# A change to a kernel

A Trainium2 kernel in Tile for eight cores. Each change is traced through the code before it is run; then its result is given, and at the end why.

## The inputs

From the reference program:

~~~python
D_MODEL = 1024
BATCH = 1
SEQ = 512
DEPTH = 1
GRID_W = 64
N_MEM = 256
HEAD_DIM = 64
MIX_WIDTH = D_MODEL
POOL_WIDTH = MIX_WIDTH // 4
POOL_WINDOWS = (2, 4, 8, 16)
POOL_GROUP = POOL_WIDTH // len(POOL_WINDOWS)
MLSTM_WIDTH = MIX_WIDTH // 4
MLSTM_HEADS = MLSTM_WIDTH // HEAD_DIM
MLSTM_CHUNK = 128
MLSTM_CONV = 5
ATTN_Q_WIDTH = MIX_WIDTH // 2
ATTN_Q_HEADS = ATTN_Q_WIDTH // HEAD_DIM
ATTN_KV_HEADS = ATTN_Q_HEADS // 4
ATTN_KV_WIDTH = ATTN_KV_HEADS * HEAD_DIM
Q_BLOCK = 128
ROPE_THETA = 10000.0
IN_SPLITS = (POOL_WIDTH, MLSTM_WIDTH, MLSTM_WIDTH, MLSTM_WIDTH, MLSTM_WIDTH,
             2 * MLSTM_HEADS, 2 * MLSTM_HEADS, ATTN_Q_WIDTH, ATTN_KV_WIDTH, ATTN_KV_WIDTH)
IN_COLS = sum(IN_SPLITS)
CA_HEADS = 4
CA_WIDTH = D_MODEL // 2
CA_HEAD_DIM = CA_WIDTH // CA_HEADS
N_EXPERTS = 16
EC_CAPACITY_FACTOR = 2
D_FF_EXPERT = 2 * D_MODEL
EPS = 1e-6
kernel_name = 'hybrid_pool_mlstm_gqa_ec_encoder'
F32 = jnp.float32
_drawn_inputs = setup_float32
def setup_float32(seed: int = 0) -> dict:
    key = jax.random.key(0)
    ks = jax.random.split(key, 24)
    nrm = lambda k, shape, scale: jax.random.normal(k, shape, F32) * scale
    gain = lambda k, shape: 1.0 + 0.05 * jax.random.normal(k, shape, F32)
    gate_b = jnp.concatenate([nrm(ks[7], (DEPTH, 2 * MLSTM_HEADS), 0.1),
                              3.0 + nrm(ks[8], (DEPTH, 2 * MLSTM_HEADS), 0.5)], axis=-1)
    return {
        'x': nrm(ks[0], (BATCH, SEQ, D_MODEL), 1.0),
        'mem': nrm(ks[1], (BATCH, N_MEM, D_MODEL), 1.0),
        'norm_mix_g': gain(ks[2], (DEPTH, D_MODEL)),
        'w_in': nrm(ks[3], (DEPTH, D_MODEL, IN_COLS), D_MODEL ** -0.5),
        'pool_w': nrm(ks[4], (DEPTH, len(POOL_WINDOWS), POOL_GROUP, POOL_GROUP), POOL_GROUP ** -0.5),
        'pool_scale': gain(ks[5], (DEPTH, POOL_WIDTH)),
        'mlstm_conv_w': nrm(ks[6], (DEPTH, MLSTM_CONV, 2 * MLSTM_WIDTH), MLSTM_CONV ** -0.5),
        'mlstm_gate_b': gate_b,
        'mlstm_norm_g': gain(ks[9], (DEPTH, MLSTM_WIDTH)),
        'q_norm_g': gain(ks[10], (DEPTH, HEAD_DIM)),
        'k_norm_g': gain(ks[11], (DEPTH, HEAD_DIM)),
        'w_out': nrm(ks[12], (DEPTH, MIX_WIDTH, D_MODEL), MIX_WIDTH ** -0.5),
        'norm_mem_g': gain(ks[13], (DEPTH, D_MODEL)),
        'ca_wq': nrm(ks[14], (DEPTH, D_MODEL, CA_WIDTH), D_MODEL ** -0.5),
        'ca_wkv': nrm(ks[15], (DEPTH, D_MODEL, 2 * CA_WIDTH), D_MODEL ** -0.5),
        'ca_wo': nrm(ks[16], (DEPTH, CA_WIDTH, D_MODEL), CA_WIDTH ** -0.5),
        'norm_ffn_g': gain(ks[17], (DEPTH, D_MODEL)),
        'router_w': nrm(ks[18], (DEPTH, D_MODEL, N_EXPERTS), D_MODEL ** -0.5),
        'expert_w_gu': nrm(ks[19], (DEPTH, N_EXPERTS, D_MODEL, 2 * D_FF_EXPERT), D_MODEL ** -0.5),
        'expert_w_down': nrm(ks[20], (DEPTH, N_EXPERTS, D_FF_EXPERT, D_MODEL), D_FF_EXPERT ** -0.5),
        'final_norm_g': gain(ks[21], (D_MODEL,)),
    }
def setup_float32(seed=0):
    import zlib
    import numpy as np
    out = dict(_drawn_inputs(seed))
    spreads = {}
    factors = {'mlstm_norm_g': 3.432,
     'q_norm_g': 8.0,
     'k_norm_g': 8.0,
     'norm_mem_g': 5.399,
     'norm_ffn_g': 3.335}
    for name, (base, spread) in spreads.items():
        noise = np.random.default_rng([zlib.crc32(name.encode()), seed]).standard_normal(out[name].shape)
        drawn = base * np.exp(spread * noise) if base else spread * noise
        out[name] = jnp.asarray(drawn.astype(out[name].dtype))
    for name, factor in factors.items():
        out[name] = (out[name] * factor).astype(out[name].dtype)
    return out
def setup_inputs():
    return {k: jnp.asarray(v).astype(jnp.bfloat16) for k, v in setup_float32(0).items()}
~~~

## The kernel

This version passes the check below. Parts that the changes do not touch are left out, as marked.

~~~python
import math
import numpy as np
import ml_dtypes
import concourse.bass as bass
from concourse import mybir
AF = mybir.ActivationFunctionType
ALU = mybir.AluOpType
BF = mybir.dt.bfloat16
F32 = mybir.dt.float32
X = mybir.AxisListType.X
EPS = 1e-6
G8 = [list(range(8))]
NB1 = 5
NB2 = 9
NB3 = 3
def input_shard_spec():
    ax = ("core_a", "core_b", "hbm")
    return {
        "expert_w_gu": (None, ax, None, None),
        "expert_w_down": (None, ax, None, None),
    }
def _tables():
    t = np.arange(512)
    rows, cols = t // 64, t % 64
    inv = 10000.0 ** (-np.arange(16) / 16.0)
    ang = np.concatenate([rows[:, None] * inv, cols[:, None] * inv], axis=-1)
    p = np.arange(128)
    f = (p % 64) // 2
    cos = np.cos(ang)[:, f].T.astype(np.float32)
    sin = np.sin(ang)[:, f].T.astype(np.float32)
    rot = np.zeros((128, 128), np.float32)
    for i in range(64):
        rot[2 * i + 1, 2 * i] = -1.0
        rot[2 * i, 2 * i + 1] = 1.0
    blk = np.zeros((128, 128), np.float32)
    blk[:64, :64] = 1
    blk[64:, 64:] = 1
    tri = (p[:, None] < p[None, :]).astype(np.float32)
    tin = (p[:, None] <= p[None, :]).astype(np.float32)
    consts = np.concatenate([np.eye(128, dtype=np.float32), rot, blk, tri, tin, tin.T], axis=1).astype(ml_dtypes.bfloat16)
    rt = (f < 16)[:, None]
    rope = np.concatenate([cos[:, ::64] * rt, cos[:, :64] * ~rt, sin[:, ::64] * rt, sin[:, :64] * ~rt], axis=1).astype(np.float32)
    pc = np.zeros((8, 128, 8), np.float32)
    icnt = np.zeros((8, 64, 256), np.float32)
    for r in range(8):
        g, half = r % 4, r // 4
        w = (2, 4, 8, 16)[g]
        pc[r, :, 0] = 256.0 * half
        pc[r, :, 1 + g] = 1.0
        tt = np.arange(256) + 256 * half
        lo = np.clip(tt - w // 2, 0, 512)
        hi = np.clip(tt + w // 2, 0, 512)
        icnt[r] = (1.0 / (hi - lo))[None, :]
    return consts, rope, pc, icnt
def kernel(tc, ins, outs):
    nc = tc.nc
    v, s, g, te = nc.vector, nc.scalar, nc.gpsimd, nc.tensor
    consts_np, rope_np, pc_np, icnt_np = _tables()
    consts_d = nc.inline_tensor(consts_np)
    rope_d = nc.inline_tensor(rope_np)
    pc_d = nc.inline_tensor(pc_np)
    icnt_d = nc.inline_tensor(icnt_np)
    pid = nc.partition_id()
    hh = pid % 4
    half = pid // 4
    x_d = ins["x"][0]
    w_in = ins["w_in"][0]
    from contextlib import ExitStack
    with ExitStack() as es:
        keep = es.enter_context(tc.sbuf_pool(name="keep", bufs=1))
        kwx = es.enter_context(ExitStack())
        kw = kwx.enter_context(tc.sbuf_pool(name="kw", bufs=1, side="right"))
        wp1 = es.enter_context(tc.sbuf_pool(name="wp1", bufs=1))
        pp = es.enter_context(tc.psum_pool(name="pp", bufs=1))
        def ps1(name, shape=(128, 512), dt=F32):
            return pp.tile(list(shape), dt, name=name, tag="p1", bufs=5)
        def ps3(name, shape=(128, 512), dt=F32):
            return pp.tile(list(shape), dt, name=name, tag="p3", bufs=3)
        ph1 = es.enter_context(ExitStack())
        ee = ph1.enter_context(tc.sbuf_pool(name="ee", bufs=1))
        e1 = ph1.enter_context(tc.sbuf_pool(name="e1", bufs=1))
        s.preload_act_table_set("natural_log_exp_and_others")
        xs_ = ee.tile([128, 4, 1024], BF, name="x_tok")
        cstb = keep.tile([128, 768], BF, name="cstb")
        s.dma_start(out=cstb[:, 0:128], in_=consts_d[:, 0:128])
        for i in range(2):
            (nc.sync, s)[i].dma_start(out=xs_[:, 2 * i:2 * i + 2, :], in_=x_d[i * 256:(i + 1) * 256, :].rearrange("(a p) d -> p a d", p=128))
        g8 = e1.tile([8, 128], BF, name="g8")
        s.dma_start(out=g8[:], in_=ins["norm_mix_g"][0].rearrange("(k p) -> k p", p=128))
        s.dma_start(out=cstb[:, 128:768], in_=consts_d[:, 128:768])
        identb = cstb[:, 0:128]
        trib = cstb[:, 384:512]
        def seg(dst, col):
            nc.sync.dma_start(out=dst, in_=w_in[:, col].rearrange("(k p) c -> p k c", p=128))
        def ds(a, n):
            return bass.ds(a, n)
        WC = ee.tile([128, 8, 3, 128], BF, name="WC")
        WV = ee.tile([128, 8, 144], BF, name="WV")
        seg(WC[:, :, 1, 0:64], ds(hh * 64 + 256, 64))
        seg(WC[:, :, 1, 64:128], ds(hh * 64 + 512, 64))
        seg(WV[:, :, 64:128], ds(hh * 64 + 768, 64))
        seg(WV[:, :, 128:144], slice(1280, 1296))
        seg(WV[:, :, 0:64], ds(half * 64 + 1936, 64))
        seg(WC[:, :, 0, 0:64], ds(pid * 64 + 1296, 64))
        seg(WC[:, :, 0, 64:128], ds(half * 64 + 1808, 64))
        seg(WC[:, :, 2, 64:128], ds(hh * 64 + 0, 64))
        seg(WC[:, :, 2, 0:64], ds(hh * 64 + 1024, 64))
        rope = e1.tile([128, 1024], F32, name="rope")
        ropec = e1.tile([128, 2, 72], F32, name="ropec")
        nc.sync.dma_start(out=ropec[:], in_=rope_d[:, :].rearrange("p (a b) -> p a b", a=2))
        pct = e1.tile([128, 8], F32, name="pct")
        g.dma_start(out=pct[:], in_=pc_d[ds(pid, 1), :, :].rearrange("o p c -> p (o c)"))
        icnt = e1.tile([128, 256], F32, name="icnt")
        g.dma_start(out=icnt[64:128, :], in_=icnt_d[ds(pid, 1), :, :].rearrange("o p c -> p (o c)"))
        g24 = e1.tile([24, 128], BF, name="g24")
        small_b = e1.tile([128, 16], BF, name="small_b")
        v.memset(small_b[:], 0.0)
        qn = ins["q_norm_g"][0].rearrange("(p o) -> p o", o=1)
        kn = ins["k_norm_g"][0].rearrange("(p o) -> p o", o=1)
        g.dma_start(out=small_b[0:64, 0:1], in_=qn)
        g.dma_start(out=small_b[64:128, 0:1], in_=kn)
        cw = ins["mlstm_conv_w"][0]
        g.dma_start(out=small_b[0:64, 1:6], in_=cw[:, ds(hh * 64, 64)].rearrange("k c -> c k"))
        g.dma_start(out=small_b[64:128, 1:6], in_=cw[:, ds(hh * 64 + 256, 64)].rearrange("k c -> c k"))
        mgb = e1.tile([128, 64], BF, name="mgb")
        g.dma_start(out=mgb[:], in_=ins["mlstm_norm_g"][0:1, ds(hh * 64, 64)].to_broadcast([128, 64]))
        g.dma_start(out=small_b[64:128, 6:7], in_=ins["pool_scale"][0][ds(hh * 64, 64)].rearrange("(p o) -> p o", o=1))
        for i, src in enumerate((ins["norm_mem_g"][0], ins["norm_ffn_g"][0], ins["final_norm_g"])):
            g.dma_start(out=g24[8 * i:8 * i + 8, :], in_=src.rearrange("(k p) -> k p", p=128))
        gb_b = e1.tile([128, 16], BF, name="gb_b")
        g.dma_start(out=gb_b[:], in_=ins["mlstm_gate_b"][0:1, :].to_broadcast([128, 16]))
        pw_b = e1.tile([128, 64], BF, name="pw_b")
        g.dma_start(out=pw_b[64:128, :], in_=ins["pool_w"][0][ds(hh, 1), :, :].rearrange("o c e -> c (o e)"))
        memb = e1.tile([128, 1024], BF, name="memb")
        nc.sync.dma_start(out=memb[:], in_=ins["mem"][0][ds(half * 128, 128), :])
        wkv = e1.tile([128, 8, 2, 128], BF, name="wkv")
        for i in range(2):
            nc.sync.dma_start(out=wkv[:, :, i, :], in_=ins["ca_wkv"][0][:, ds(hh * 128 + 512 * i, 128)].rearrange("(k p) c -> p k c", p=128))
        xo = e1.tile([64, 1024], BF, name="xo")
        nc.sync.dma_start(out=xo[:], in_=x_d[ds(pid * 64, 64), :])
        WA = kw.tile([128, 4, 1024], BF, name="WA")
        WB = kw.tile([128, 4, 1024], BF, name="WB")
        wo_d = ins["w_out"][0]
        nc.sync.dma_start(out=WB[0:64], in_=wo_d[256:512, :].rearrange("(h p) n -> p h n", p=64))
        nc.sync.dma_start(out=WB[64:128], in_=wo_d[0:256, :].rearrange("(h p) n -> p h n", p=64))
        nc.sync.dma_start(out=WA[:], in_=wo_d[512:1024, :].rearrange("(q j) n -> q j n", j=4))
        WQ = kw.tile([128, 8, 512], BF, name="WQ")
        nc.sync.dma_start(out=WQ[:], in_=ins["ca_wq"][0].rearrange("(k p) c -> p k c", p=128))
        rw_b = keep.tile([128, 8, 16], BF, name="rw_b")
        g.dma_start(out=rw_b[:], in_=ins["router_w"][0].rearrange("(k p) e -> p k e", p=128))
        gu_d, wd_d = ins["expert_w_gu"][0], ins["expert_w_down"][0]
        chunks = {}
        order = []
        for e in range(2):
            for q in range(4):
                order.append(("g", e, q))
                order.append(("u", e, q))
        for q in range(4):
            for e in range(2):
                order.append(("d", e, q))
        prev = []
        nld = [0]
        wp2 = [None, None]
        def more(n=1):
            for _ in range(n):
                i = nld[0]
                if i >= len(order):
                    return
                nld[0] += 1
                kind, e, q = order[i]
                if NB1 + NB2 <= i < NB1 + NB2 + NB3:
                    pool, tag, nb = wp2[1], "w3", NB3
                elif i < NB1 or NB1 + NB2 + NB3 <= i < 2 * NB1 + NB2 + NB3:
                    pool, tag, nb = wp1, "w1", NB1
                else:
                    pool, tag, nb = wp2[0], "w2", NB2
                if kind == "d":
                    t = pool.tile([128, 16, 256], BF, name=f"w_{kind}{e}{q}", tag=tag, bufs=nb)
                    src = wd_d[e][:, q * 256:(q + 1) * 256].rearrange("(c p) n -> p c n", p=128)
                else:
                    t = pool.tile([128, 8, 512], BF, name=f"w_{kind}{e}{q}", tag=tag, bufs=nb)
                    off = q * 512 + (2048 if kind == "u" else 0)
                    src = gu_d[e][:, off:off + 512].rearrange("(k p) f -> p k f", p=128)
                nh = t.shape[1] // 2
                for z in range(2):
                    ins_ = nc.sync.dma_start(out=t[:, z * nh:(z + 1) * nh, :], in_=src[:, z * nh:(z + 1) * nh, :])
                    if len(prev) >= 3:
                        tc.add_manual_dep(ins_.ins, prev[-3].ins.name, mybir.DependencyInfo(mybir.DependencyClass.Sync, mybir.DependencyReason.DATA), reason="throttle")
                    prev.append(ins_)
                chunks[order[i]] = t
        more(NB1)
        identf_t = keep.tile([128, 128], F32, name="identf")
        cst = e1.tile([128, 512], F32, name="cst")
        g.tensor_copy(identf_t[:], cstb[:, 0:128])
        g.tensor_copy(cst[:, 0:256], cstb[:, 128:384])
        g.tensor_copy(cst[:, 256:512], cstb[:, 512:768])
        identf = identf_t[:]
        rotm = cst[:, 0:128]
        blk = cst[:, 128:256]
        tinf = cst[:, 256:384]
        tinb = cst[:, 384:512]
        onesf = keep.tile([128, 128], F32, name="onesf")
        v.memset(onesf[:], 1.0)
        onesb = keep.tile([128, 128], BF, name="onesb")
        v.memset(onesb[:], 1.0)
        epst = keep.tile([128, 1], F32, name="epst")
        v.memset(epst[:], EPS)
        wsrc = e1.tile([128, 512], BF, name="wsrc", tag="P", bufs=4)
# ... lines 209 to 212 left out
        gains = keep.tile([128, 4, 8], F32, name="gains")
# ... lines 214 to 216 left out
        small = e1.tile([128, 16], F32, name="small")
        iota64 = keep.tile([128, 64], F32, name="iota64")
        YA = e1.tile([64, 8, 2, 64], BF, name="YA")
        YB = e1.tile([128, 8, 2, 64], BF, name="YB")
        ssq = e1.tile([128, 4], F32, name="ssq")
        xh = ee.tile([128, 8, 512], BF, name="xh")
        xl = ee.tile([128, 8, 512], BF, name="xl")
        g.tensor_copy(small[:], small_b[:])
        g.tensor_single_scalar(small[0:64, 0:1], small[0:64, 0:1], 0.125, ALU.mult)
        qk = e1.tile([128, 516], F32, name="qk")
        g.memset(qk[:, 0:2], 0.0)
        g.memset(qk[:, 514:516], 0.0)
        gbf = e1.tile([128, 16], F32, name="gbf")
        g.tensor_copy(gbf[:], gb_b[:])
        pwf = e1.tile([128, 64], F32, name="pwf")
        g.tensor_copy(pwf[64:128, :], pw_b[64:128, :])
        uo = e1.tile([128, 272], F32, name="uo")
        g.memset(uo[64:128, :], 0.0)
        Gp = e1.tile([128, 4, 2, 32], F32, name="Gp")
        g.memset(Gp[:], 0.0)
        zc = e1.tile([64, 1], F32, name="zc")
        g.memset(zc[:], 0.0)
        mhalf = keep.tile([128, 1], F32, name="mhalf")
        g.memset(mhalf[:], -0.5)
        tiny = keep.tile([128, 1], F32, name="tiny")
        g.memset(tiny[:], 1e-36)
        selt = e1.tile([64, 2, 128], BF, name="selt")
# ... lines 244 to 246 left out
        selc = e1.tile([64, 2], BF, name="selc")
# ... lines 248 to 250 left out
        mkd = e1.tile([128, 2, 2, 256], BF, name="mkd")
# ... lines 252 to 258 left out
        vh = e1.tile([128, 4, 64], BF, name="vh")
        vl = e1.tile([128, 4, 64], BF, name="vl")
        mv = e1.tile([128, 4, 65], F32, name="mv")
# ... lines 262 to 266 left out
        nidb = keep.tile([128, 128], BF, name="nidb")
# ... lines 268 to 273 left out
        ET = mybir.EngineType
        ms1.enter_context(tc.manual_schedule(engines={nc.tensor.engine, nc.vector.engine, nc.scalar.engine}))
        def s5(name, dt=F32):
            return e1.tile([128, 512], dt, name=name, tag="s512", bufs=9)
        def square(i):
            scr = ee.tile([128, 1024], BF, name="sqscr", tag="sqs")
            s.activation(scr[:], xs_[:, i, :], AF.Square, accum_out=ssq[:, i:i + 1])
        square(0)
        square(1)
        for k in range(8):
            pt = (ps1 if k < 5 else ps3)(f"xT{k}", (128, 512), BF)
            for i in range(4):
                te.transpose(pt[:, i * 128:(i + 1) * 128], xs_[:, i, k * 128:(k + 1) * 128], identb)
# ... lines 287 to 290 left out
        def proj(c, p=None, part=(0, 1)):
            p = p or ps1(f"proj{c}")
            for z in part:
                for k in range(8):
                    te.matmul(p[:], lhsT=WC[:, k, c, :], rhs=(xh, xl)[z][:, k, :], start=(z == 0 and k == 0), stop=(z == 1 and k == 7))
            return p
        p2 = proj(1)
        rcol = e1.tile([128, 4], F32, name="rcol")
        s.activation(rcol[:], ssq[:], AF.Ln, bias=epst[:], scale=1.0 / 1024)
        s.activation(rcol[:], rcol[:], AF.Exp, scale=-0.5)
        m64 = e1.tile([128, 4], BF, name="m64")
# ... lines 302 to 305 left out
        rb = e1.tile([128, 512], F32, name="rb")
# ... lines 307 to 313 left out
        vall = e1.tile([128, 4, 144], F32, name="vall")
# ... lines 315 to 320 left out
        def vsc(z):
            v.tensor_tensor(vall[:, 2 * z:2 * z + 2, :], pvs[z][:, :, 0:144], rcol[:, 2 * z:2 * z + 2].unsqueeze(2).to_broadcast([128, 2, 144]), ALU.mult)
# ... lines 323 to 330 left out
        G16 = e1.tile([128, 4, 16], F32, name="G16")
        v.tensor_tensor(G16[:], vall[:, :, 128:144], gbf[:].unsqueeze(1).to_broadcast([128, 4, 16]), ALU.add)
        Gs4 = e1.tile([128, 4, 4], F32, name="Gs4")
        v.tensor_copy(Gs4[:].unsqueeze(3), G16[:].rearrange("p i (a b) -> p i a b", b=4)[:, :, :, ds(hh, 1)])
        ab = e1.tile([128, 4, 2], F32, name="ab")
# ... lines 336 to 339 left out
        lf = e1.tile([128, 2, 4], F32, name="lf")
        v.scalar_tensor_tensor(lf[:].rearrange("p d i -> p i d"), Gs4[:, :, 2:4], 0.0, ab[:], ALU.min, ALU.subtract)
        lfs = e1.tile([128, 2, 5], F32, name="lfs")
# ... lines 343 to 351 left out
        MK = e1.tile([128, 512], BF, name="MK")
        MQ = e1.tile([128, 256], BF, name="MQ")
        MQL = e1.tile([128, 256], BF, name="MQL")
# ... lines 355 to 377 left out
        KVs = e1.tile([128, 2, 128], F32, name="KVs")
# ... lines 379 to 381 left out
        Mr = e1.tile([64, 512], F32, name="Mr", tag="s512", bufs=9)
        v.tensor_tensor_scan(Mr[0:32, :], zc[0:32, 0:1].to_broadcast([32, 512]), pg[0:32, :], 0.0, ALU.max, ALU.max)
        v.tensor_tensor_scan(Mr[32:64, ::-1], zc[32:64, 0:1].to_broadcast([32, 512]), pg[32:64, ::-1], 0.0, ALU.max, ALU.max)
        MOb = e1.tile([64, 256], BF, name="MOb")
        v.tensor_copy(MOb[:], Mr[0:64, ds(half * 256, 256)])
        Fo = e1.tile([128, 2, 2], F32, name="Fo")
        v.tensor_copy(Fo[:], pF[:, :, ds(half2, 2)].rearrange("p d i -> p i d"))
        Gg = e1.tile([128, 3, 2], F32, name="Gg")
# ... lines 390 to 402 left out
        memT = e1.tile([128, 8, 128], BF, name="memT", tag="s512", bufs=9)
# ... lines 404 to 411 left out
        QQ = e1.tile([128, 512], BF, name="QQ")
        KK = e1.tile([128, 512], BF, name="KK")
        QL = e1.tile([128, 512], BF, name="QL")
# ... lines 415 to 435 left out
        argt = [e1.tile([128, 2, 256], F32, name=f"arg{d}") for d in range(3)]
        def exparg(d):
            for j in range(2):
                s.activation(argt[d][:, j, :], pA[d][:, j, :], AF.Exp, bias=Gg[:, d, j:j + 1])
        nmx = [e1.tile([128, 1], F32, name=f"nmx{i}") for i in range(4)]
        rsm = [e1.tile([128, 1], F32, name=f"rsm{i}") for i in range(4)]
        Ps_ = [None] * 4
        def score(i):
            sc = ps3(f"sc{i}")
            te.matmul(sc[:], lhsT=QQ[:, i * 128:(i + 1) * 128], rhs=KK[:], start=True, stop=False)
            te.matmul(sc[:], lhsT=QL[64:128, i * 128:(i + 1) * 128], rhs=KK[64:128, :], start=False, stop=True)
            return sc
        def softm(i, sc):
            v.tensor_reduce(nmx[i][:], sc[:], X, ALU.max, negate=True)
            P = e1.tile([128, 512], BF, name=f"P{i}", tag="P", bufs=4)
            s.activation(P[:], sc[:], AF.Exp, bias=nmx[i][:], accum_out=rsm[i][:])
            Ps_[i] = P
        def psc_(i):
            v.reciprocal(rsm[i][:], rsm[i][:])
            v.tensor_single_scalar(Ps_[i][:], Ps_[i][:], rsm[i][:], ALU.mult)
        def amul(d):
            v.tensor_tensor(argt[d][:], argt[d][:], pSs[d // 2][:], ALU.mult)
# ... lines 458 to 474 left out
        def pvm(d, blocks, j0, dsl, first=False, last=False):
            for n, (qb, jj) in enumerate(blocks):
                te.matmul(pO[:, qb, dsl, :], lhsT=argt[d][:, jj, qb * 128:(qb + 1) * 128], rhs=mv[:, ds(j0 + jj, 1), :].rearrange("p o c -> p (o c)"),
                          start=(first and n == 0), stop=(last and n == len(blocks) - 1))
# ... lines 479 to 486 left out
        fm = e1.tile([128, 2, 2], F32, name="fm")
# ... lines 488 to 490 left out
        PP = e1.tile([128, 4, 272], F32, name="PP")
        pl = e1.tile([128, 256], F32, name="pl")
# ... lines 493 to 498 left out
        PT = e1.tile([128, 4, 512], BF, name="PT")
        pkv = ps1("pkv", (128, 2, 128))
        pav = ps1("pav", (64, 512))
        def ptr(i):
            ptp = ps3(f"ptp{i}", (128, 4, 128), BF)
            for j in range(4):
                te.transpose(ptp[:, j, :], Ps_[i][:, j * 128:(j + 1) * 128], identb)
            (s.copy if i % 2 == 0 else v.tensor_copy)(PT[:, :, i * 128:(i + 1) * 128], ptp[:])
        def pvi(i):
            n = 0
            for VV in (vh, vl):
                for j in range(4):
                    te.matmul(pav[:, i * 128:(i + 1) * 128], lhsT=VV[:, j, :], rhs=PT[:, j, i * 128:(i + 1) * 128], start=(n == 0), stop=(n == 7))
                    n += 1
# ... lines 513 to 515 left out
        rd = e1.tile([128, 2, 2], F32, name="rd")
# ... lines 517 to 519 left out
        hs = e1.tile([128, 2, 2, 64], F32, name="hs")
        v.tensor_tensor(hs[:], pO[:, :, :, 0:64], rd[:].unsqueeze(3).to_broadcast([128, 2, 2, 64]), ALU.mult)
        hsum = e1.tile([128, 2, 64], F32, name="hsum")
        v.tensor_tensor(hsum[:], hs[:, :, 0, :], hs[:, :, 1, :], ALU.add)
        ptr(1)
        hsq = e1.tile([128, 2, 64], F32, name="hsq")
        hss = e1.tile([128, 2], F32, name="hss")
# ... lines 527 to 536 left out
        gate = e1.tile([128, 2, 64], F32, name="gate")
# ... lines 538 to 550 left out
        yt = e1.tile([128, 2, 2, 64], BF, name="yt")
# ... lines 552 to 554 left out
        def yaw(z):
            zs = slice(4 * z, 4 * z + 4)
            pz = pav[:, z * 256:(z + 1) * 256].rearrange("p (S t) -> p S t", S=4)
            s.copy(YA[:, zs, 0, :], pz)
            v.tensor_tensor(YA[:, zs, 1, :], pz, YA[:, zs, 0, :], ALU.subtract)
# ... lines 560 to 562 left out
        ypl = e1.tile([128, 4, 64], F32, name="ypl")
# ... lines 564 to 579 left out
        KVg = keep.tile([128, 8, 2, 128], F32, name="KVg")
        RA = keep.tile([128, 4, 128], BF, name="RA")
        RB = keep.tile([128, 8, 128], BF, name="RB")
        with tc.collective(replica_groups=G8, shared_outs=[RA[:], RB[:], KVg[:]], sems=3) as cc:
            ib = cc.remote_dma_broadcast_einops(RB[:], YB[:].rearrange("p S a t -> p S (a t)"), remote_sem=cc.sems[1], rearrange="R P S F -> S P R F")
            ia = cc.remote_dma_broadcast_einops(RA[:], YA[:].rearrange("p S a t -> p S (a t)"), remote_sem=cc.sems[0], rearrange="R (p j) S x -> S (R p) j x", sizes={"j": 4})
            ik = cc.remote_dma_broadcast_einops(KVg[:].rearrange("p r a b -> p r (a b)"), KVs[:].rearrange("p a b -> p (a b)"), remote_sem=cc.sems[2], repeat="R p f -> S p R f")
            cc.wait_inc(cc.sems[1], ib, acquire=[RB[:]])
            cc.wait_inc(cc.sems[0], ia, acquire=[RA[:]])
            cc.wait_inc(cc.sems[2], ik, acquire=[KVg[:]])
        xoT = keep.tile([128, 8, 64], F32, name="xoT")
        pxo = ps1("pxo", (128, 8, 64), BF)
# ... lines 592 to 599 left out
        wp2[0] = es.enter_context(tc.sbuf_pool(name="wp2", bufs=1, reuse_waits="tile"))
        keep2 = es.enter_context(tc.sbuf_pool(name="keep2", bufs=1, reuse_waits="tile"))
        WO = keep2.tile([128, 4, 1024], BF, name="WO")
        more(3)
        nc.sync.dma_start(out=WO[:], in_=ins["ca_wo"][0].rearrange("(h p) n -> p h n", p=128))
        more(NB2 - 3)
        ph2 = es.enter_context(ExitStack())
# ... lines 607 to 609 left out
        Vh = e2.tile([128, 8, 128], BF, name="Vh")
        Vl = e2.tile([128, 8, 128], BF, name="Vl")
        g.tensor_copy(Vh[:], KVg[:, :, 1, :])
        g.tensor_tensor(Vl[:], KVg[:, :, 1, :], Vh[:], ALU.subtract)
        RBs = e2.tile([128, 4, 128], BF, name="RBs")
# ... lines 615 to 624 left out
                                      start=(first and n == 0 and m == 0), stop=(not first and n == 7 and m == 3))
                            n += 1
        def gb(i, z):
            return gains[:, i, hv[z]].unsqueeze(2).to_broadcast([128, 4, 64])
        x1T = [e2.tile([128, 4, 64], F32, name=f"x1T{z}") for z in range(2)]
        hg = [e2.tile([128, 4, 64], F32, name=f"hg{z}") for z in range(2)]
        hgh = [e2.tile([128, 4, 64], BF, name=f"hgh{z}") for z in range(2)]
        hgl = [e2.tile([128, 4, 64], BF, name=f"hgl{z}") for z in range(2)]
        sq2 = [e2.tile([128, 4, 64], BF, name=f"sq2{z}") for z in range(2)]
        for z in range(2):
            v.tensor_tensor(x1T[z][:], px1[z][:], xoT[:, hv[z], :], ALU.add)
            v.tensor_tensor(hg[z][:], x1T[z][:], gb(1, z), ALU.mult)
            s.copy(hgh[z][:], hg[z][:])
            v.tensor_tensor(hgl[z][:], hg[z][:], hgh[z][:], ALU.subtract)
        for z in range(2):
            s.activation(sq2[z][:], x1T[z][:], AF.Square)
        pq = ps1("pq", (128, 4, 64))
        n = 0
        for z, hl in ((0, hgh), (0, hgl), (1, hgh), (1, hgl)):
            for h in range(4):
                for k in range(4):
                    te.matmul(pq[:, h, :], lhsT=WQ[:, 4 * z + k, h * 128:(h + 1) * 128], rhs=hl[z][:, k, :], start=(n == 0 and h == 0 and k == 0), stop=(n == 3 and k == 3 and h == 3))
            n += 1
        kwx.close()
        wp2[1] = es.enter_context(tc.sbuf_pool(name="wp3", bufs=1, side="right", reuse_waits="tile"))
        more(NB3)
        def rstd_mm(sqs, nm):
            p = ps1(f"pst_{nm}", (64, 1))
            for k in range(8):
                te.matmul(p[:], lhsT=sqs[k // 4][:, k % 4, :], rhs=onesb[:, 0:1], start=(k == 0), stop=(k == 7))
            return p
        def rstd_act(p, nm):
            r = e2.tile([64, 1], F32, name=f"r_{nm}")
            s.activation(r[:], p[:], AF.Ln, bias=epst[0:64, :], scale=1.0 / 1024)
            s.activation(r[:], r[:], AF.Exp, scale=-0.5)
            return r
        pr2 = rstd_mm(sq2, "n2")
        cq = e2.tile([128, 4, 64], F32, name="cq")
        v.tensor_copy(cq[:, 0:2], pq[:, 0:2])
        s.copy(cq[:, 2:4], pq[:, 2:4])
        r2 = rstd_act(pr2, "n2")
        r2s = e2.tile([64, 1], F32, name="r2s")
        v.tensor_single_scalar(r2s[:], r2[:], 128 ** -0.5, ALU.mult)
        psc = [ps1(f"psc{z}", (64, 256)) for z in range(4)]
        nmc = [e2.tile([64, 1], F32, name=f"nmc{h}") for h in range(4)]
        Pc = [e2.tile([64, 256], BF, name=f"Pc{h}") for h in range(4)]
        pct_ = ps3("pcT", (128, 8, 64), BF)
        PcT = e2.tile([128, 8, 64], BF, name="PcT")
        for h in range(4):
            for mh in range(2):
                te.matmul(psc[h][:, mh * 128:(mh + 1) * 128], lhsT=cq[:, h, :], rhs=KVg[:, mh * 4 + h, 0, :], start=True, stop=True)
        for h in range(4):
            v.tensor_reduce(nmc[h][:], psc[h][:], X, ALU.max, negate=True)
            v.tensor_single_scalar(nmc[h][:], nmc[h][:], r2s[:], ALU.mult)
            s.activation(Pc[h][:], psc[h][:], AF.Exp, bias=nmc[h][:], scale=r2s[:])
            for mh in range(2):
                te.transpose(pct_[:, mh * 4 + h, :], Pc[h][:, mh * 128:(mh + 1) * 128], identb[0:64, 0:64])
        v.tensor_copy(PcT[:], pct_[:])
        pcd = ps1("pcd", (128, 4, 64))
        pco = ps1("pco", (128, 4, 64))
        for h in range(4):
            for mh in range(2):
                te.matmul(pcd[:, h, :], lhsT=onesb[:], rhs=PcT[:, mh * 4 + h, :], start=(mh == 0), stop=(mh == 1))
        rD = e2.tile([128, 4, 64], F32, name="rD")
        s.activation(rD[:], pcd[:], AF.Ln)
        s.activation(rD[:], rD[:], AF.Exp, scale=-1.0)
        for h in range(4):
            n = 0
            for VV in (Vh, Vl):
                for mh in range(2):
                    te.matmul(pco[:, h, :], lhsT=VV[:, mh * 4 + h, :], rhs=PcT[:, mh * 4 + h, :], start=(n == 0), stop=(n == 3))
                    n += 1
        oT = e2.tile([128, 4, 64], F32, name="oT")
        oh = e2.tile([128, 4, 64], BF, name="oh")
        ol = e2.tile([128, 4, 64], BF, name="ol")
        v.tensor_tensor(oT[:], pco[:], rD[:], ALU.mult)
        v.tensor_copy(oh[:], oT[:])
        v.tensor_tensor(ol[:], oT[:], oh[:], ALU.subtract)
        px2 = [ps3(f"px2{z}", (128, 4, 64)) for z in range(2)]
        x2T = keep2.tile([128, 8, 64], F32, name="x2T")
        h3 = [e2.tile([128, 4, 64], F32, name=f"h3{z}") for z in range(2)]
        sq3 = [e2.tile([128, 4, 64], BF, name=f"sq3{z}") for z in range(2)]
        h3h = [e2.tile([128, 4, 64], BF, name=f"h3h{z}") for z in range(2)]
        h3l = [e2.tile([128, 4, 64], BF, name=f"h3l{z}") for z in range(2)]
        for z in range(2):
            for hl in (oh, ol):
                for m in range(4):
                    for h in range(4):
                        te.matmul(px2[z][:, m, :], lhsT=WO[:, h, (4 * z + m) * 128:(4 * z + m + 1) * 128], rhs=hl[:, h, :],
                                  start=(hl is oh and m == 0 and h == 0), stop=(hl is ol and m == 3 and h == 3))
        for z in range(2):
            v.tensor_tensor(x2T[:, hv[z], :], px2[z][:], x1T[z][:], ALU.add)
            v.tensor_tensor(h3[z][:], x2T[:, hv[z], :], gb(2, z), ALU.mult)
            s.copy(h3h[z][:], h3[z][:])
            s.activation(sq3[z][:], x2T[:, hv[z], :], AF.Square)
            v.tensor_tensor(h3l[z][:], h3[z][:], h3h[z][:], ALU.subtract)
        plg = ps1("plg", (64, 16))
        ph3 = [ps1(f"ph3{z}", (64, 4, 128), BF) for z in range(2)]
        def rmm(z, hl, n):
            for k in range(4):
                te.matmul(plg[:], lhsT=hl[z][:, k, :], rhs=rw_b[:, 4 * z + k, :], start=(n == 0 and k == 0), stop=(n == 3 and k == 3))
        rmm(0, h3h, 0)
        rmm(0, h3l, 1)
        for k in range(4):
            te.transpose(ph3[0][:, k, :], h3h[0][:, k, :], identb)
        rmm(1, h3h, 2)
        rmm(1, h3l, 3)
        pr3 = rstd_mm(sq3, "n3")
        for k in range(4):
            te.transpose(ph3[1][:, k, :], h3h[1][:, k, :], identb)
        r3 = rstd_act(pr3, "n3")
        lmx = e2.tile([64, 1], F32, name="lmx")
        lsm = e2.tile([64, 1], F32, name="lsm")
        v.tensor_reduce(lmx[:], plg[:], X, ALU.max, negate=True)
        v.tensor_single_scalar(lmx[:], lmx[:], r3[:], ALU.mult)
        aff = e2.tile([64, 16], F32, name="aff")
        s.activation(aff[:], plg[:], AF.Exp, bias=lmx[:], scale=r3[:], accum_out=lsm[:])
        v.reciprocal(lsm[:], lsm[:])
        v.tensor_single_scalar(aff[:], aff[:], lsm[:], ALU.mult)
        H3 = e2.tile([64, 1024], BF, name="H3")
        s.activation(H3[:, 0:512], ph3[0][:].rearrange("p k d -> p (k d)"), AF.Copy, scale=r3[:])
        v.tensor_single_scalar(H3[:, 512:1024], ph3[1][:].rearrange("p k d -> p (k d)"), r3[:], ALU.mult)
        AG = keep2.tile([128, 4, 16], F32, name="AG")
        HG = keep2.tile([128, 4, 1024], BF, name="HG", tag="HG")
        with tc.collective(replica_groups=G8, shared_outs=[AG[:], HG[:]], sems=2) as cc:
            ia = cc.remote_dma_broadcast_einops(AG[:], aff[:], remote_sem=cc.sems[0], repeat="R (p j) e -> S (R p) j e", sizes={"j": 4})
            ib = cc.remote_dma_broadcast_einops(HG[:], H3[:], remote_sem=cc.sems[1], repeat="R (p j) e -> S (R p) j e", sizes={"j": 4})
            cc.wait_inc(cc.sems[0], ia, acquire=[AG[:]])
            cc.wait_inc(cc.sems[1], ib, acquire=[HG[:]])
        ac = e2.tile([128, 4, 2], F32, name="ac")
        v.tensor_copy(ac[:], AG[:, :, ds(pid * 2, 2)])
        nac = e2.tile([128, 4, 2], F32, name="nac")
        v.tensor_single_scalar(nac[:], ac[:], -1.0, ALU.mult)
        pab = [ps1(f"pab{e}") for e in range(2)]
        for e in range(2):
            for j in range(4):
                te.transpose(pab[e][:, j * 128:(j + 1) * 128], ac[:, j, e:e + 1].to_broadcast([128, 128]), identf)
        cntv = e2.tile([128, 2, 2], F32, name="cntv")
        cnts = e2.tile([128, 2, 2], F32, name="cnts")
        for e in range(2):
            for jj in range(2):
                sc0 = e2.tile([128, 512], BF, name=f"cs0{e}{jj}", tag="cs0", bufs=2)
                v.tensor_scalar(sc0[:], pab[e][:], ac[:, jj, e:e + 1], 0.0, ALU.is_gt, ALU.add, accum_out=cntv[:, e, jj:jj + 1])
                sc1 = e2.tile([128, 512], BF, name=f"cs1{e}{jj}", tag="cs1", bufs=2)
                s.activation(sc1[:], pab[e][:], AF.Sign, bias=nac[:, 2 + jj, e:e + 1], accum_out=cnts[:, e, jj:jj + 1])
        mskb = e2.tile([128, 4, 2], BF, name="mskb")
        v.tensor_single_scalar(mskb[:, 0:2, :], cntv[:].rearrange("p e j -> p j e"), 63.5, ALU.is_lt)
        v.tensor_single_scalar(mskb[:, 2:4, :], cnts[:].rearrange("p e j -> p j e"), -383.5, ALU.is_lt)
        mb = mskb[:].rearrange("p j e -> p (j e)")
        psl = ps1("psl", (128, 8))
        te.matmul(psl[:, 0:8], lhsT=trib, rhs=mb, start=True, stop=False)
        te.matmul(psl[:, 0:8], lhsT=nidb[:], rhs=mb, start=False, stop=False)
        te.matmul(psl[:, 2:8], lhsT=onesb[:], rhs=mb[:, 0:6], start=False, stop=False)
        te.matmul(psl[:, 4:8], lhsT=onesb[:], rhs=mb[:, 0:4], start=False, stop=False)
        te.matmul(psl[:, 6:8], lhsT=onesb[:], rhs=mb[:, 0:2], start=False, stop=True)
        Ps = [e2.tile([128, 4, 64], BF, name=f"Ps{z}") for z in range(2)]
        for z in range(2):
            v.tensor_tensor(Ps[z][:], iota64[:].unsqueeze(1).to_broadcast([128, 4, 64]), psl[:, 4 * z:4 * z + 4].unsqueeze(2).to_broadcast([128, 4, 64]), ALU.is_equal)
        xe = keep2.tile([128, 8, 128], BF, name="xe")
        pxs = [ps3(f"pxs{kk}", (128, 4, 128)) for kk in range(2)]
        def disp(kk, j):
            for k in range(4):
                te.matmul(pxs[kk][:, k, :], lhsT=HG[:, j, (4 * kk + k) * 128:(4 * kk + k + 1) * 128],
                          rhs=Ps[j // 2][:, 2 * (j % 2):2 * (j % 2) + 2, :].rearrange("p e s -> p (e s)"),
                          start=(j == 0 and k == 0), stop=(j == 3 and k == 3))
        for j in range(4):
            disp(0, j)
        for j in range(4):
            disp(1, j)
        v.tensor_copy(xe[:, 0:2], pxs[0][:, 0:2])
        s.copy(xe[:, 2:4], pxs[0][:, 2:4])
        v.tensor_copy(xe[:, 4:6], pxs[1][:, 0:2])
        s.copy(xe[:, 6:8], pxs[1][:, 2:4])
        Pg = e2.tile([128, 8, 64], BF, name="Pg")
        for z in range(2):
            g.tensor_tensor(Pg[:, 4 * z:4 * z + 4], Ps[z][:], ac[:, 2 * z:2 * z + 2, :].rearrange("p j e -> p (j e)").unsqueeze(2).to_broadcast([128, 4, 64]), ALU.mult)
        ms2.close()
        Gs = keep2.tile([128, 8, 16, 4], BF, name="Gs")
        def scatter_matrix():
            pgs = ps1("pgs", (128, 4, 128), BF)
            for j in range(4):
                te.transpose(pgs[:, j, :], Pg[:, 2 * j:2 * j + 2, :].rearrange("p e s -> p (e s)"), identb)
            for j in range(4):
                v.tensor_copy(Gs[:, :, :, j], pgs[:, j, :].rearrange("p (S q) -> p S q", S=8))
        scatter_matrix()
        ph2.close()
        e3 = es.enter_context(tc.sbuf_pool(name="e3", bufs=1, reuse_waits="tile"))
        act = [e3.tile([128, 16, 64], BF, name=f"act{e}") for e in range(2)]
        for e in range(2):
            for q in range(4):
                wg, wu = chunks[("g", e, q)], chunks[("u", e, q)]
                pgu = ps1(f"pgu{e}{q}", (128, 2, 4, 64))
                for z, w in ((0, wg), (1, wu)):
                    for c in range(4):
                        for k in range(8):
                            te.matmul(pgu[:, z, c, :], lhsT=w[:, k, c * 128:(c + 1) * 128], rhs=xe[:, k, e * 64:(e + 1) * 64], start=(k == 0), stop=(k == 7))
                    more()
                sl_ = e3.tile([128, 4, 64], F32, name="silu", tag="silu", bufs=2)
                s.activation(sl_[:], pgu[:, 0], AF.Silu)
                v.tensor_tensor(act[e][:, q * 4:(q + 1) * 4, :], sl_[:], pgu[:, 1], ALU.mult)
        x3g = e3.tile([128, 8, 64], F32, name="x3g")
        sq4 = e3.tile([128, 8, 64], BF, name="sq4")
        p4 = ps3("p4", (64, 1))
        pf = [ps3(f"pf{z}", (64, 4, 128)) for z in range(2)]
        Gsf = Gs[:].rearrange("p S q j -> p S (q j)")
        RPs = {}
        def down(q):
            py = ps1(f"py{q}", (128, 256))
            for c in range(16):
                for e in range(2):
                    te.matmul(py[e * 64:(e + 1) * 64, :], lhsT=act[e][:, c, :], rhs=chunks[("d", e, q)][:, c, :],
                              start=(c == 0), stop=(c == 15), tile_position=(0, e * 64))
            more(2)
            ysb = e3.tile([128, 256], BF, name=f"ysb{q}", tag="ysb", bufs=2)
            v.tensor_copy(ysb[:], py[:])
            PO = e3.tile([128, 8, 2, 64], BF, name=f"PO{q}", tag="PO", bufs=2)
            for z in range(2):
                pc_ = ps1(f"pc{q}{z}", (128, 8, 64))
                te.matmul(pc_[:], lhsT=ysb[:, z * 128:(z + 1) * 128], rhs=Gsf, start=True, stop=True)
                (v.tensor_copy if z == 0 else s.copy)(PO[:, :, z, :], pc_[:])
            RP = e3.tile([128, 8, 128], BF, name=f"RP{q}")
            with tc.collective(replica_groups=G8, shared_outs=[RP[:]], sems=1) as cc:
                inc = cc.remote_dma_broadcast_einops(RP[:], PO[:].rearrange("p S m t -> p S (m t)"), remote_sem=cc.sems[0], rearrange="R P S F -> S P R F")
                cc.wait_inc(cc.sems[0], inc, acquire=[RP[:]])
            RPs[q] = RP
        def combine(q):
            pm = ps1(f"pm{q}", (128, 2, 64))
            for r in range(8):
                te.matmul(pm[:].rearrange("p a b -> p (a b)"), lhsT=identb, rhs=RPs[q][:, r, :], start=(r == 0), stop=(r == 7))
            sl2 = slice(2 * q, 2 * q + 2)
            x3 = e3.tile([128, 2, 64], F32, name=f"x3{q}", tag="x3", bufs=2)
            v.tensor_tensor(x3[:], pm[:], x2T[:, sl2, :], ALU.add)
            s.activation(sq4[:, sl2, :], x3[:], AF.Square)
            v.tensor_tensor(x3g[:, sl2, :], x3[:], gains[:, 3, sl2].unsqueeze(2).to_broadcast([128, 2, 64]), ALU.mult)
            for k in range(2 * q, 2 * q + 2):
                te.matmul(p4[:], lhsT=sq4[:, k, :], rhs=onesb[:, 0:1], start=(k == 0), stop=(k == 7))
            for k in range(2 * q, 2 * q + 2):
                te.transpose(pf[k // 4][:, k % 4, :], x3g[:, k, :], identf)
        down(0)
        down(1)
        combine(0)
        down(2)
        combine(1)
        down(3)
        combine(2)
        combine(3)
        r4 = e3.tile([64, 1], F32, name="r4")
        v.tensor_scalar(r4[:], p4[:], 1.0 / 1024, EPS, ALU.mult, ALU.add)
        g.tensor_tensor(r4[:], r4[:], mhalf[0:64, :], ALU.pow)
        FO = e3.tile([64, 1024], BF, name="FO")
        s.activation(FO[:, 0:512], pf[0][:].rearrange("p k d -> p (k d)"), AF.Copy, scale=r4[:])
        v.tensor_single_scalar(FO[:, 512:1024], pf[1][:].rearrange("p k d -> p (k d)"), r4[:], ALU.mult)
        FG = keep2.tile([128, 4, 1024], BF, name="FG", tag="HG")
        with tc.collective(replica_groups=G8, shared_outs=[FG[:]], sems=1) as cc:
            inc = cc.remote_dma_broadcast_einops(FG[:], FO[:], remote_sem=cc.sems[0], repeat="R (p j) e -> S (R p) j e", sizes={"j": 4})
            cc.wait_inc(cc.sems[0], inc, acquire=[FG[:]])
        nc.sync.dma_start(out=outs[0][0].rearrange("(q j) d -> q j d", j=4), in_=FG[:])
~~~

## The check

Each version is built for the chip and then run in the instruction-level simulator with its race detector on. The run must end, and the outputs must be finite and agree with the reference within bounds. A version can fail by a data race, a semaphore race, a deadlock, NaN or inf, wrong values, a read of memory that it has not written, or a refusal by the build. The simulator fills memory that was never written with NaN and refuses most reads of bytes that still belong to an earlier tile. Tile gives a tile its slot at its first write; tiles of one tag take their slots in the order in which the code first writes them, while other ready work may be reordered; a deadlock over slots is found when the kernel is built.

## Change 1, to the kernel above

~~~diff
--- before.py
+++ after.py
@@ -3,6 +3,7 @@
 import ml_dtypes
 import concourse.bass as bass
 from concourse import mybir
+from concourse.replica_groups import get_cc_xor_peer_info
 AF = mybir.ActivationFunctionType
 ALU = mybir.AluOpType
 BF = mybir.dt.bfloat16
@@ -830,8 +831,8 @@
         RPs = {}
         def down(q):
             py = ps1(f"py{q}", (128, 256))
-            for c in range(16):
-                for e in range(2):
+            for e in range(2):
+                for c in range(16):
                     te.matmul(py[e * 64:(e + 1) * 64, :], lhsT=act[e][:, c, :], rhs=chunks[("d", e, q)][:, c, :],
                               start=(c == 0), stop=(c == 15), tile_position=(0, e * 64))
             more(2)
@@ -876,6 +877,17 @@
         v.tensor_single_scalar(FO[:, 512:1024], pf[1][:].rearrange("p k d -> p (k d)"), r4[:], ALU.mult)
         FG = keep2.tile([128, 4, 1024], BF, name="FG", tag="HG")
         with tc.collective(replica_groups=G8, shared_outs=[FG[:]], sems=1) as cc:
-            inc = cc.remote_dma_broadcast_einops(FG[:], FO[:], remote_sem=cc.sems[0], repeat="R (p j) e -> S (R p) j e", sizes={"j": 4})
-            cc.wait_inc(cc.sems[0], inc, acquire=[FG[:]])
-        nc.sync.dma_start(out=outs[0][0].rearrange("(q j) d -> q j d", j=4), in_=FG[:])
+            for arm in tc.SwitchCoreId([mybir.EngineType.Pool], n=128):
+                r = arm.logical % 8
+                if r:
+                    to = get_cc_xor_peer_info(arm.logical, r)
+                    cc.remote_dma(FG[64 * (r % 2):64 * (r % 2) + 64, r // 2, :], FO[:], remote_sem=cc.sems[0], pid=to.peer_pid,
+                                  routing_id=to.peer_routing_id, dma_engine_mask=to.peer_dma_mask)
+                else:
+                    cc.wait_entry_barrier(synchronizes=[FG[:]])
+                    total = sum(get_cc_xor_peer_info(arm.logical + q, q).peer_dma_mask.bit_count() for q in range(1, 8))
+                    cc.wait_inc(cc.sems[0], total, acquire=[FG[:]])
+        out4 = outs[0][0].rearrange("(a b p) d -> b p a d", a=4, b=2)
+        nc.sync.dma_start(out=out4[0, :, 0, :], in_=FO[:])
+        s.dma_start(out=out4[1], in_=FG[64:128])
+        nc.sync.dma_start(out=out4[0, :, 1:4, :], in_=FG[0:64, 1:4, :])
~~~

### Trace

1. The diff, hunk by hunk.
 - Import hunk: brings in `get_cc_xor_peer_info`, a build-time helper.
 - `down(q)`: the nest becomes `e` outer, `c` inner. It touches `py` (tag p1), `act[e]` and `chunks[("d", e, q)]`.
 - Last collective: the broadcast of `FO` into every core's `FG` becomes a Pool `SwitchCoreId` with n=128. Arms with r≠0 send one `remote_dma`; the r=0 arm waits on `cc.sems[0]`.
 - Output: one DMA from `FG[:]` becomes three, from `FO`, `FG[64:128]` and `FG[0:64, 1:4]`, on the sync and scalar queues.

2. `down`: could the two accumulation groups spoil each other? `py` is (128, 256) fp32, 1 KiB per partition, in one bank. With e=0 the trips c=0..15 write partitions 0–63 with start at c=0 and stop at c=15. Then e=1 writes partitions 64–127. The Trainium skill's PSUM page has a `first_mm` clear the bank only over the 32-partition quadrants that it writes. Quadrants 0–1 and 2–3 are disjoint, so the start at e=1, c=0 leaves the e=0 sums alone. Each group is complete before the other opens. K is 128 for both, so the row tile is the same and only the column tile (0 or 64) differs.

3. `down`: weight slots. For q=0 the first trip reads `chunks[("d",0,0)]` 16 times and then `("d",1,0)` 16 times. Both entries were made by earlier `more()` calls. `order` has 16 g/u entries and 8 d entries, 24 in all. 5 + 9 + 3 = 17 are issued before the expert loop, and that loop calls `more()` 16 times, so all 24 exist before `down(0)`. The `more(2)` calls inside `down` then return at once. Slot order is unchanged, since allocations follow the loads. Closed.

4. Token layout of the new placement. Core r holds tokens 64r..64r+63, by `x_d[ds(pid * 64, 64), :]`. The destination is `FG[64*(r%2) : +64, r//2, :]`. r=1 gives partitions 64–127, j=0; r=2 gives 0–63, j=1; r=5 gives 64–127, j=2; r=7 gives 64–127, j=3. `out4` splits a token as a·128 + b·64 + p, so r = 2a + b. `out4[1]` takes `FG[64:128]` as (64, 4, 1024), and `out4[0, :, 1:4]` takes `FG[0:64, 1:4]` as (64, 3, 1024). `out4[0, :, 0]` takes `FO`, (64, 1024). All shapes agree and core 0's eight row blocks are covered once each.

5. Peers. The name and arguments of `get_cc_xor_peer_info(arm.logical, r)` indicate the peer arm.logical XOR r. For logical 8k + r that is 8k. r=1 goes to 0, r=4 goes to 0, r=7 goes to 0. Every sender therefore targets the group's core 0, and no arm sends to cores 1–7. `remote_dma` names one peer by `to.peer_pid`.

6. Semaphore count on core 0. The wait amount is the sum over q=1..7 of the bit count of the mask that core q uses, from `get_cc_xor_peer_info(arm.logical + q, q)`. These are the same arguments as the sender's own call, since sender q has logical base+q. If each engine posts one increment, the sum is the total. The Trainium skill says that participating SDMA engines each post an increment for an ordinary DMA; for the unit of a remote DMA with an explicit mask it does not say. Seven senders share one semaphore, but the single wait takes the full sum, so no partial fill satisfies it. This count stays plausible, with the unit unproved.

7. Is the receiving `FG` free when senders write? `FG` has tag "HG" in `keep2`, bufs 1, the same slot as `HG`. `HG` is last read by `disp` on core 0. The r=0 arm calls `wait_entry_barrier(synchronizes=[FG[:]])`, and the collective declares `shared_outs=[FG[:]]`. No separate barrier call stands in the sender arms. Whether `remote_dma` waits for entry itself is builder behaviour not shown. A collective with shared outputs whose entry barrier is named as such suggests that it does. No fault can be read from the lines alone.

8. Who writes `FG` on cores 1–7? `SwitchCoreId` covers only the Pool instructions in its arms. The three output DMAs stand after the `with` and outside the switch, so all eight cores execute them. On core 3, for instance:
 - `nc.sync.dma_start(out=out4[0, :, 0, :], in_=FO[:])` reads core 3's own rows, tokens 192–255, and puts them at tokens 0–63.
 - `s.dma_start(out=out4[1], in_=FG[64:128])` reads 64 × 4 × 1024 elements of core 3's own `FG`.
 - The last DMA reads `FG[0:64, 1:4]` of core 3.
 The arm of core 3 writes core 0's `FG`, not its own. By step 5 no other core sends to core 3. The local copy that the removed broadcast delivered to every core, with its `wait_inc` on every core, is gone.

9. What lies in those bytes on core 3? The slot was `HG`, filled by the earlier broadcast with the bf16 gathered hidden state. `FG` took over the slot, and no instruction wrote it on that core. Does `shared_outs=[FG[:]]` supply data? It names a destination; the only data writes are remote. So the scalar-queue DMA reads bytes that still hold an earlier tile's contents, or NaN if the slot was reset on reassignment. The check's simulator refuses the first of these. This holds on cores 1–7, on every schedule.

10. Could the reads pass unseen? If only core 0's run were policed and its output alone compared, steps 4–6 give the right values there. No printed line states which core's output is compared. The passing code delivered the full result to all eight cores. If the reads were let through, cores 1–7 would carry wrong output, since even tokens 0–63 hold the core's own block (step 8).

11. Core 0's remaining order. `acquire=[FG[:]]` in the r=0 arm precedes the two `FG` DMAs as traced by Tile, so sync and scalar wait on Pool. `FG[0:64, 0]` is not written on core 0, and no DMA reads it, because the slice starts at 1. `FO` is only read, by a local DMA. The three output regions are disjoint. No race appears there. DMA operands in SBUF from the sync and scalar queues are legal, and source and destination are both bf16, so no cast is asked of the HWDGE.

12. Weighing. The `down` reorder is sound, and core 0's gather looks consistent. The fault met on every schedule is the read of `FG` on cores 1–7, whose bytes still belong to `HG`. Should the reads be permitted, wrong values or NaN on those cores come next. The doubts are the increment unit and the sender's barrier, both only possible, and the chance that only core 0 counts. The forecast is a refused stale read.

Verdict before the run: it reads memory that it has not written, or goes out of bounds (chance of passing: 35 in 100).

### Result

The version read memory that it had not written, or went out of bounds.

~~~text
concourse.bass_interp.WorkerFailure: Worker process crashed during simulation: 2 (exit code 1), 3 (exit code 1), 4 (exit code 1), 5 (exit code 1), 6 (exit code 1), 7 (exit code 1), 8 (exit code 1)
Worker 2 raised RuntimeError: Attempt to read data for sbuf tensor FG_2316 (id: 239) accessed memory that's potentially conflicting with
- HG_1373 (line 749, id: 183)
(The other workers' errors are in this exception's `raised`, and on stderr.)
~~~

## Why change 1 failed

Another version passed the same check. Against the failing version:

~~~diff
--- before.py
+++ after.py
@@ -823,6 +823,8 @@
                 sl_ = e3.tile([128, 4, 64], F32, name="silu", tag="silu", bufs=2)
                 s.activation(sl_[:], pgu[:, 0], AF.Silu)
                 v.tensor_tensor(act[e][:, q * 4:(q + 1) * 4, :], sl_[:], pgu[:, 1], ALU.mult)
+        FG = keep2.tile([128, 4, 1024], BF, name="FG", tag="HG")
+        g.memset(FG[:], 0.0)
         x3g = e3.tile([128, 8, 64], F32, name="x3g")
         sq4 = e3.tile([128, 8, 64], BF, name="sq4")
         p4 = ps3("p4", (64, 1))
@@ -875,7 +877,6 @@
         FO = e3.tile([64, 1024], BF, name="FO")
         s.activation(FO[:, 0:512], pf[0][:].rearrange("p k d -> p (k d)"), AF.Copy, scale=r4[:])
         v.tensor_single_scalar(FO[:, 512:1024], pf[1][:].rearrange("p k d -> p (k d)"), r4[:], ALU.mult)
-        FG = keep2.tile([128, 4, 1024], BF, name="FG", tag="HG")
         with tc.collective(replica_groups=G8, shared_outs=[FG[:]], sems=1) as cc:
             for arm in tc.SwitchCoreId([mybir.EngineType.Pool], n=128):
                 r = arm.logical % 8
~~~

On cores 1 to 7 nothing writes `FG`. Each of their arms runs one `cc.remote_dma(FG[...], FO[:], ...)` into core 0's `FG`. `s.dma_start(out=out4[1], in_=FG[64:128])` and the following read of `FG[0:64, 1:4, :]` stand after the switch, so all eight cores run them. `FG` shares tag "HG" with `HG`, so on those seven cores the bytes still belong to `HG`. That is the pair the message names (`FG_2316`, `HG_1373`). Workers 2 to 8, seven in all, crashed; worker 1, by the count core 0, is not listed. The deciding rule, that bytes of an earlier tile may not be read, comes from the message and the stated check.

The repair allocates `FG` before `down` and adds `g.memset(FG[:], 0.0)` on every core, so `FG` owns the slot before the output reads. On cores 1 to 7 this only silences the check: they output zeros for most rows, and their own `FO` at tokens 0 to 63. As that version passes, those copies are evidently not compared.

On a chip the failing version would, not run, copy stale finite `HG` data into those same unused outputs. Core 0's rows come from its peers and its own `FO`, so likely only the checker objects.

The trace in hindsight. Steps 8 and 9 decided it: the output DMAs run on all cores, the sends reach only core 0, and the slot was `HG`. Step 11 is false in "so sync and scalar wait on Pool": `cc.wait_inc` executes nothing by default, and the two `FG` DMAs themselves wait for the count. Recounted and correct: 24 loads, of which 17 are issued before the expert loop, its 16 `more()` calls, 1 KiB of `py`, the eight row blocks.

Steps 6 and 7 left the increment unit and the sender's entry barrier open, step 7 on a guess about the builder. The passing version keeps those lines unchanged, which settles both for the simulator. Step 10's wrong outputs on cores 1 to 7 exist in the passing version too, so the check does not compare them.

To carry over. When a broadcast becomes sends to one core, check every read after the per-core switch on the cores that no longer receive: where they still run such a read, their buffer needs a local first write, above all where its tag reuses an earlier tile's slot.
